# A change to a kernel

A Trainium2 kernel in raw Bass. Each change is traced through the code before it is run; then its result is given, and at the end why.

## The inputs

From the reference program:

~~~python
D_MODEL = 1024
BATCH = 1
SEQ = 256
DEPTH = 1
PLE_DIM = 256
NORM_EPS = 1e-6
NEG_INF = -1e30
N_BRANCH = 4
BRANCH_WIDTH = D_MODEL // 2
ATTN_BLOCK = 128
SWA_HEADS = 8
SWA_KV_HEADS = 2
SWA_HEAD_DIM = 64
SWA_WINDOW = 128
HGRN_HEADS = 4
HGRN_KEY_DIM = 128
HGRN_VAL_DIM = 128
HGRN_CHUNK = 32
HGRN_MIN_F = 1e-6
NSA_HEADS = 8
NSA_KV_HEADS = 2
NSA_HEAD_DIM = 64
NSA_CMP_LEN = 32
NSA_CMP_STRIDE = 16
NSA_CMP_HIDDEN = 256
NSA_SEL_LEN = 64
NSA_TOP_N = 16
NSA_WINDOW = 512
NSA_FORCE_SCORE = 1e6
SSM_HEADS = 8
SSM_HEAD_DIM = 64
SSM_GROUPS = 2
SSM_STATE = 64
SSM_CONV = 4
SSM_CHUNK = 64
SSM_INNER = SSM_HEADS * SSM_HEAD_DIM
SSM_CONV_DIM = SSM_INNER + 2 * SSM_GROUPS * SSM_STATE
MOE_GROUPS = 4
MOE_EXPERTS_PER_GROUP = 8
MOE_EXPERTS = MOE_GROUPS * MOE_EXPERTS_PER_GROUP
MOE_TOP_K = 2
MOE_FF = D_MODEL // 4
IN_WIDTH = sum(w for _, w in IN_SPLITS)
kernel_name = 'hybrid_parallel_swa_hgrn2_nsa_ssd_hmoe'
~~~

The reference program's inputs, by name, type and shape:

~~~text
x: float32 [1, 256, 1024]
p: float32 [1, 1, 256, 256]
w_in: float32 [1, 1024, 9504]
g_mix: float32 [1, 1024]
attn_sinks: float32 [1, 8]
hgrn_lower_bounds: float32 [1, 512]
hgrn_norm_g: float32 [1, 512]
nsa_pos_k: float32 [1, 32, 64]
nsa_pos_v: float32 [1, 32, 64]
nsa_cmp_w1_k: float32 [1, 2048, 256]
nsa_cmp_w2_k: float32 [1, 256, 64]
nsa_cmp_w1_v: float32 [1, 2048, 256]
nsa_cmp_w2_v: float32 [1, 256, 64]
ssm_conv_w: float32 [1, 4, 768]
ssm_conv_b: float32 [1, 768]
ssm_dt_bias: float32 [1, 8]
ssm_A_log: float32 [1, 8]
ssm_D: float32 [1, 8]
ssm_norm_g: float32 [1, 512]
w_branch: float32 [1, 4, 512, 1024]
w_out: float32 [1, 1024, 1024]
g_ffn: float32 [1, 1024]
w_router_grp: float32 [1, 1024, 4]
w_router_exp: float32 [1, 1024, 32]
w_exp_gate: float32 [1, 32, 1024, 256]
w_exp_up: float32 [1, 32, 1024, 256]
w_exp_down: float32 [1, 32, 256, 1024]
g_ple: float32 [1, 1024]
w_ple_gate: float32 [1, 1024, 1024]
w_ple_proj: float32 [1, 256, 1024]
g_final: float32 [1024]
~~~

## The kernel

This version passes the check below. Parts that the changes do not touch are left out, as marked.

~~~python
from contextlib import ExitStack
import concourse.bass as bass
import numpy as np
from concourse import mybir
F32 = mybir.dt.float32
ALU = mybir.AluOpType
ACT = mybir.ActivationFunctionType
X = mybir.AxisListType.X
P = 128
T = 256
QT = T // P
D = 1024
KD = D // P
HEADS, HD = 8, 64
CMP_LEN, CMP_STRIDE = 32, 16
N_CMP = (T - CMP_LEN) // CMP_STRIDE + 1
CMP_PAIRS = CMP_LEN // 2
# ... lines 18 to 23 stand in the diff
NEG = -1e30
GELU_A, GELU_B = 0.7978845608028654, 0.044715
# ... lines 26 to 38 stand in the diff
    i, j = np.arange(P)[:, None], np.arange(P)[None, :]
    c[:, C_ID:C_ID + P] = i == j
# ... lines 41 to 53 left out
    c[:, C_IOTA:C_BIAS] = np.arange(EXPERTS)[None, :]
    for h in range(HEADS):
        at = C_BIAS + h * 3 * P
# ... lines 57 to 62 stand in the diff
        self.sem, self.n = sem, 0
    def on(self, ins):
        ins.then_inc(self.sem, 1)
        self.n += 1
        return self.n
def hybrid_layer(nc, a):
    ctx = ExitStack()
    with ctx:
        def sb(name, n):
            return ctx.enter_context(nc.sbuf_tensor("s_" + name, [P, n], F32))
        def sem(name):
            return ctx.enter_context(nc.semaphore(name))
# ... lines 75 to 79 left out
        p_dram = a["p"][0, 0].rearrange("(q p) d -> p q d", p=P)
        ring = [sb(f"wslot{i}", SLOT) for i in range(SLOTS)]
# ... lines 82 to 88 stand in the diff
        q_swa, q_nsa = sb("q_swa", 1024), sb("q_nsa", 1024)
        kc_raw, vc_raw = sb("kc_raw", 512), sb("vc_raw", 512)
        gate_raw, dt_raw = sb("gate_raw", QT * 24), sb("dt_raw", QT * 8)
        z_seg = sb("z_seg", 1024)
        hq, hf, hi, hg = sb("hq", 1024), sb("hf", 1024), sb("hi", 1024), sb("hg", 1024)
# ... lines 94 to 99 stand in the diff
            v = small[:, so[0]:so[0] + n]
            so[0] += n
# ... lines 102 to 104 left out
        def wk(n, at=None):
# ... lines 106 to 111 left out
        ident = cst[:, C_ID:C_ID + P]
        tri64, blk64 = cst[:, C_TRI64:C_TRI64 + P], cst[:, C_BLK64:C_BLK64 + P]
        tri32 = cst[:, C_TRI32:C_TRI32 + P]
        cm32, cm64 = cst[:, C_CM32:C_CM32 + 4], cst[:, C_CM64:C_CM64 + 2]
        scan_keep = cst[:, C_SCAN:C_SCAN + T]
# ... lines 117 to 129 stand in the diff
        vcP = wk(480).rearrange("p (g l c) -> p g l c", g=2, l=CMP_PAIRS)
        hid = wk(256).rearrange("p (v h g c) -> p v h g c", v=2, h=2, g=2)
# ... lines 132 to 167 left out
        ps = ctx.enter_context(nc.psum_tensor("ps", [P, 8, 512], F32))
        ssq, ms, rms, rstd = sm(2), sm(2), sm(2), sm(2)
# ... lines 170 to 181 left out
        cdec = sm(16)
        sssq, sms, srms, srstd = sm(2), sm(2), sm(2), sm(2)
# ... lines 184 to 194 stand in the diff
        ld_x = [sem("ld_x0"), sem("ld_x1")]
        ld_moe, ld_p = sem("ld_moe"), sem("ld_p")
        ld_w = [sem(f"ld_w{i}") for i in range(SLOTS)]
        dve_step, act_step, pool_step = sem("dve_step"), sem("act_step"), sem("pool_step")
        ssq_done, ms_done, sqrt_done = sem("ssq_done"), sem("ms_done"), sem("sqrt_done")
        xn_done, xT_done, hT_done = sem("xn_done"), sem("xT_done"), sem("hT_done")
        vec_t, vec_ready, zeroed = sem("vec_t"), sem("vec_ready"), sem("zeroed")
        proj_done, seg_ready = sem("proj_done"), sem("seg_ready")
        scores_done, max_done, sink_ready = sem("scores_done"), sem("max_done"), sem("sink_ready")
        exp_done, prob_done = sem("exp_done"), sem("prob_done")
        pT_done, pT_copied, pv_done, y_copied = sem("pT_done"), sem("pT_copied"), sem("pv_done"), sem("y_copied")
        gate_tanh = sem("gate_tanh")
        cmp_in, cmp_hid, cmp_gel, cmp_tanh, cmp_hready = (
            sem("cmp_in"), sem("cmp_hid"), sem("cmp_gel"), sem("cmp_tanh"), sem("cmp_hready"))
        cmp_kv, cmp_kvc, cmp_sc, cmp_sub, cmp_exp, cmp_p, cmp_pT, cmp_pTc = (
            sem("cmp_kv"), sem("cmp_kvc"), sem("cmp_sc"), sem("cmp_sub"), sem("cmp_exp"), sem("cmp_p"),
            sem("cmp_pT"), sem("cmp_pTc"))
        h_arg, h_exp, h_f, h_log, hg_tanh = sem("h_arg"), sem("h_exp"), sem("h_f"), sem("h_log"), sem("hg_tanh")
        h_diff, h_e, h_ops = sem("h_diff"), sem("h_e"), sem("h_ops")
        h_A, h_Am, h_U, h_S, h_O, h_osb, h_iB, h_sq = (
            sem("h_A"), sem("h_Am"), sem("h_U"), sem("h_S"), sem("h_O"), sem("h_osb"), sem("h_iB"), sem("h_sq"))
        h_ms, h_rms, h_y, h_yT, h_yTc = sem("h_ms"), sem("h_rms"), sem("h_y"), sem("h_yT"), sem("h_yTc")
        dt_arg, dt_log, s_conv, s_tanh, s_silu = sem("dt_arg"), sem("dt_log"), sem("s_conv"), sem("s_tanh"), sem("s_silu")
        s_X, s_Xcopy, s_acs, s_dec, s_B, s_Larg, s_Lexp, s_L = (
            sem("s_X"), sem("s_Xcopy"), sem("s_acs"), sem("s_dec"), sem("s_B"), sem("s_Larg"), sem("s_Lexp"), sem("s_L"))
        s_Y, s_state, s_off, s_y, s_sq, s_ms, s_rms, s_n, s_yT, s_yTc = (
            sem("s_Y"), sem("s_state"), sem("s_off"), sem("s_y"), sem("s_sq"), sem("s_ms"), sem("s_rms"), sem("s_n"),
            sem("s_yT"), sem("s_yTc"))
# ... lines 223 to 230 stand in the diff
        def cols(c0, n):
            return [(0, KD * n, w_in[:, :, c0:c0 + n])]
        def pair_cols(c0):
            return [(g * HD, w_in[:, :, c0 + g * 256:c0 + (g + 1) * 256]) for g in range(2)]
        items = []
# ... lines 236 to 261 left out
        count = [0] * SLOTS
# ... lines 263 to 267 left out
        def arrived(eng, name):
            eng.wait_ge(ld_w[slot_of[name]], landed[name])
        GRP = []
        for half in range(2):
# ... lines 272 to 280 left out
        for half in range(2):
# ... lines 282 to 285 left out
        for nm in ("hi", "hg"):
            for q in range(2):
                GRP.append((nm, nm, 512, [("tokq", 0, 512, q)]))
        for k in range(3):
            GRP.append(("xbc", "xd", 776, [("feat", (2 * k + i) * P, P) for i in range(2)]))
# ... lines 291 to 303 stand in the diff
        gpen = rt[:, 104:112].rearrange("p (q n) -> p q n", q=2)
        iom = rt[:, 128:160]
        cand = rt[:, 160:224].rearrange("p (q n) -> p q n", q=2)
        vmask = rt[:, 224:288].rearrange("p (q n) -> p q n", q=2)
        oh1 = rt[:, 288:352].rearrange("p (q n) -> p q n", q=2)
        oh2 = rt[:, 352:416].rearrange("p (q n) -> p q n", q=2)
# ... lines 310 to 320 left out
        def _(sp):
            def load(i):
                name, parts, _, _ = items[i]
                if i >= SLOTS:
                    sp.wait_ge(items[i - SLOTS][2], items[i - SLOTS][3])
                for part in parts:
                    if part[0] in ("pairs", "plain"):
                        kind, width, (at, src) = part
                        wide = ring[i % SLOTS][:, 0:KD * width].rearrange("p (c n) -> p c n", c=KD)
                        if kind == "pairs":
                            for c in range(KD):
                                dst = wide[:, c, 0:512].rearrange("p (j h d) -> p j h d", j=4, h=2)[:, :, at // HD, :]
                                sp.dma_start(dst, src[:, c, :].rearrange("p (j d) -> p j d", j=4)).then_inc(ld_w[i % SLOTS], 16)
                        else:
                            sp.dma_start(wide[:, :, at:at + src.shape[2]], src).then_inc(ld_w[i % SLOTS], 16)
                        continue
                    at, n, src = part[:3]
                    p0 = part[3] if len(part) > 3 else 0
                    np_, c, w = src.shape
                    dst = ring[i % SLOTS][p0:p0 + np_, at:at + n].rearrange("p (c n) -> p c n", c=c)
                    sp.dma_start(dst, src).then_inc(ld_w[i % SLOTS], 16)
            def rows(at, src, n):
                sp.dma_start(vrows[at:at + n, :], src).then_inc(ld_vec, 16)
            for q in range(QT):
                sp.dma_start(xv[:, q, :], x_dram[:, q, :]).then_inc(ld_x[q], 16)
            sp.dma_start(cst[:, 0:C_BIAS], a["cst"][:, 0:C_BIAS]).then_inc(ld_cst, 16)
# ... lines 347 to 354 left out
            rows(V_PV, a["nsa_pos_v"][0].rearrange("(l m) d -> l (m d)", m=2), 16)
            load(0)
# ... lines 357 to 363 stand in the diff
                load(i)
            sp.wait_ge(s_yTc, 2)
# ... lines 366 to 400 stand in the diff
            sp.wait_ge(o_dma, 32)
        @block.tensor
        def _(pe):
            def mm(out, lhsT, rhs, start, stop):
                return pe.matmul(out, lhsT, rhs, start=start, stop=stop, skip_group_check=True)
            def norm_T(m):
                for k in range(4):
                    for i in range(2):
# ... lines 409 to 416 stand in the diff
            pe.transpose(ps[:, 6, 0:V_ALL], vrows[0:V_ALL, :], ident[0:V_ALL, 0:V_ALL]).then_inc(vec_t, 1)
            norm_T(0)
            def project(g):
                name, it, width, parts = GRP[g]
                bank = g % 2
                arrived(pe, it)
                if g == 0:
                    pe.wait_ge(hT_done, 4)
# ... lines 425 to 427 left out
                at = 0
# ... lines 429 to 486 left out
            def compress_hidden():
                pe.wait_ge(cmp_in, 2)
                pe.wait_ge(y_copied, 2)
                for v, (it, src) in enumerate((("w1k", kcP), ("w1v", vcP))):
                    arrived(pe, it)
                    w = weights(it, CMP_PAIRS, 256)
                    for hc in range(2):
                        at = 256 + (v * 2 + hc) * 2 * N_CMP
# ... lines 495 to 638 left out
            def merge_gate(i):
                n, k = ORDER[i // 4], i % 4
                it = f"g{n}{k // 2}"
# ... lines 642 to 697 left out
            for q in range(QT):
                for dh in range(2):
                    arrived(pe, f"wo{dh}")
                    if q == 0 and dh == 0:
                        pe.wait_ge(u_done, 16)
                    w = weights(f"wo{dh}", KD, 512)
                    for c in range(KD):
                        last = mm(ps[:, 4 + 2 * q + dh, :], uT[:, c * T + q * P:c * T + (q + 1) * P], w[:, c, :],
# ... lines 706 to 712 stand in the diff
                for c in range(KD):
                    last = mm(ps[:, 4, 64 * q:64 * q + 36], hTv[:, c, q * P:(q + 1) * P], wrv[:, c, :], c == 0, c == KD - 1)
            last.then_inc(rt_done, 1)
            pe.wait_ge(ld_p, 16)
            for k in range(2):
                for q in range(QT):
# ... lines 719 to 770 stand in the diff
                    for c in range(2):
                        last = mm(ps[:, 4 + 2 * q + dh, :], pv_[:, c, q * P:(q + 1) * P], w[:, c, dh * 512:(dh + 1) * 512],
                                  c == 0, c == 1)
            last.then_inc(ple_p, 1)
            norm_T(2)
# ... lines 776 to 782 stand in the diff
                    last.then_inc(ple_g, 1)
        @block.scalar
        def _(act):
            cp, A = act.copy, act.activation
            def square_root(m):
                for q in range(QT):
                    if m == 0:
                        act.wait_ge(ld_x[q], 16)
# ... lines 791 to 797 stand in the diff
                for q in range(QT):
# ... lines 799 to 801 left out
            def evac(g):
# ... lines 803 to 805 left out
                if name in ("kv_swa", "kv_slc", "kv_win"):
# ... lines 807 to 810 left out
                    cp(t[:, 512:768], b[:, 256:512]).then_inc(seg_ready, 1)
# ... lines 812 to 819 left out
                dst = {0: q_swa[:, 0:512], 1: q_swa[:, 512:1024], 3: gate_raw[:, :], 4: z_seg[:, 0:512],
# ... lines 821 to 836 left out
            def y_tile(s):
                tile, _, closes = tile_of(s)
                if closes:
                    act.wait_ge(pv_done, s + 1)
                    dst = (yT_a if tile < 4 else yT_c)[:, (tile % 4) * T:(tile % 4 + 1) * T]
# ... lines 842 to 900 left out
            def ssd_exp(q):
                act.wait_ge(s_Larg, q + 1)
                for g in range(2):
                    for c in range(2):
                        t = S_CHUNK * (c + 1) - 1
                        src = ps[HD * g:HD * (g + 1), 4 + g, t:512:P]
# ... lines 907 to 909 left out
            for i in range(16):
# ... lines 911 to 927 left out
                if i == 7:
# ... lines 929 to 938 left out
                    A(sdec, sdec, ACT.Exp).then_inc(s_dec, 1)
# ... lines 940 to 957 left out
            A(gexp, gexp, ACT.Exp).then_inc(rt_exp, 1)
            act.wait_ge(rt_d, 1)
# ... lines 960 to 977 stand in the diff
                    act.wait_ge(ple_g, 2 * dh + q + 1)
                    A(gth[q][:, :], ps[:, 2 * q + dh, :], ACT.Tanh, scale=0.5).then_inc(ple_tanh, 1)
                if dh == 0:
# ... lines 981 to 983 left out
        def _(dve):
            step = Count(dve_step)
            def dep(ins):
                step.on(ins)
                dve.wait_ge(dve_step, step.n)
            tt, ts, stt, cp = dve.tensor_tensor, dve.tensor_scalar, dve.scalar_tensor_tensor, dve.tensor_copy
            def norm(m):
                for q in range(QT):
                    dve.wait_ge(ssq_done, 2 * m + q + 1)
                    ts(ms[:, q:q + 1], ssq[:, q:q + 1], 1.0 / D, EPS, ALU.mult, ALU.add).then_inc(ms_done, 1)
# ... lines 994 to 1006 stand in the diff
            dve.wait_ge(vec_t, 1)
            dep(cp(vec[:, :], ps[:, 6, 0:V_ALL]))
            to_hT(0, vec[:, V_GMIX:V_GMIX + 8])
            dve.wait_ge(ld_small, 16 * 4)
            dep(ts(nsinks, sinks, -1.0, None, ALU.mult))
            ts(vgh, vec[:, V_GH:V_GH + 4], 0.5, None, ALU.mult)
            def slot_max(s):
                _, _, _, j, br = SLOT_LIST[s]
                dve.wait_ge(scores_done, s + 1)
                if s == 0:
                    dve.wait_ge(ld_bias, 16)
# ... lines 1018 to 1069 left out
            def compress_max():
                dve.wait_ge(cmp_sc, 1)
                dep(tt(cs, ps[:, 7, 256:496].rearrange("p (h q c) -> p h q c", h=8, q=2), cbias, ALU.add))
                cv = cs.rearrange("p h q c -> p (h q) c")
                dep(dve.tensor_reduce(cmx, cv, X, ALU.max, negate=True))
                tt(cv, cv, cmx[:, :, None].to_broadcast([P, 16, N_CMP]), ALU.add).then_inc(cmp_sub, 1)
            def compress_norm():
                dve.wait_ge(cmp_exp, 1)
                dve.wait_ge(zeroed, 1)
                cv = cs.rearrange("p h q c -> p (h q) c")
# ... lines 1080 to 1136 left out
            def hgrn_ops(h):
# ... lines 1138 to 1146 left out
                half = lambda v: v.rearrange("p (c a) -> p c a", c=H_NC)[:, :, 0:H_CHUNK // 2]
# ... lines 1148 to 1283 left out
            for i in range(16):
# ... lines 1285 to 1314 left out
                if i == 10:
                    ssd_y(1)
                    dve.wait_ge(s_sq, 2)
                    ts(sms, sssq, 1.0 / 512, EPS, ALU.mult, ALU.add).then_inc(s_ms, 1)
# ... lines 1319 to 1327 left out
            for n in range(4):
                dve.wait_ge(wo_done, n + 1)
# ... lines 1330 to 1338 stand in the diff
            L4, L32 = lv[:, :, 0:4], lv[:, :, 4:36]
            def b3(v, n):
                return v[:, :, None].to_broadcast([P, 2, n])
            def first_max(out, vals, top, n):
                dep(tt(cand[:, :, 0:n], vals, b3(top, n), ALU.is_equal))
# ... lines 1344 to 1353 left out
            dep(tt(v4, v4, gpen[:, :, :, None].to_broadcast([P, 2, GROUPS, EPG]), ALU.add))
            dep(dve.tensor_reduce(m1, vmask, X, ALU.max))
            first_max(oh1, vmask, m1, EXPERTS)
            dep(stt(vmask, oh1, -3e30, vmask, ALU.mult, ALU.add))
# ... lines 1358 to 1363 stand in the diff
            dve.wait_ge(rt_e, 1)
            dep(ts(w1, e21, 1.0, None, ALU.add))
            dep(dve.reciprocal(w1, w1))
            dep(tt(w1, w1, gw, ALU.mult))
            dep(tt(w2, w1, e21, ALU.mult))
# ... lines 1369 to 1401 stand in the diff
            for dh in range(2):
                for q in range(QT):
                    dve.wait_ge(ple_tanh, 2 * dh + q + 1)
# ... lines 1405 to 1407 left out
                    stt(c, b, 0.5, c, ALU.mult, ALU.add).then_inc(x4_done, 1)
# ... lines 1409 to 1453 left out
~~~

## The check

Each version is built for the chip and then run in the instruction-level simulator with its race detector on. The run must end, and the outputs must be finite and agree with the reference within bounds. A version can fail by a data race, a semaphore race, a deadlock, NaN or inf, wrong values, a read of memory that it has not written, or a refusal by the build. The simulator fills memory that was never written with NaN and refuses most reads of bytes that still belong to an earlier tile.

## Change 1, to the kernel above

~~~diff
--- before.py
+++ after.py
@@ -18,6 +18,9 @@
 H_HEADS, H_CHUNK, H_NC = 4, 32, T // 32
 S_CHUNK = 64
 GROUPS, EXPERTS, FF = 4, 32, 256
+CAP = 32
+QUADS = EXPERTS // 4
+MAX_OVER = 2 * T // (CAP + 1)
 EPG = EXPERTS // GROUPS
 PLE = 256
 EPS = 1e-6
@@ -26,13 +29,15 @@
 SWA_Q, SWA_KV, H_Q, H_F, H_I, H_G, NSA_Q = 0, 512, 768, 1280, 1792, 2304, 2816
 NSA_KV, NSA_GATE, SSM_Z, SSM_X, SSM_DT, MERGE = 3328, 4096, 4120, 4632, 5400, 5408
 SLOTS = 3
+SLOT_E = 3 * KD * FF
 SLOT = KD * 776
 C_ID, C_TRI64, C_BLK64, C_TRI32 = 0, 128, 256, 384
 C_CM32, C_CM64, C_SCAN, C_CBIAS = 512, 516, 518, 774
 C_CVALID = C_CBIAS + HEADS * QT * N_CMP
 C_IOTA = C_CVALID + QT * N_CMP
 C_BIAS = C_IOTA + EXPERTS
-C_ALL = C_BIAS + HEADS * 3 * P
+C_MOE = C_BIAS + HEADS * 3 * P
+C_ALL = C_MOE + 2 * P
 V_GMIX, V_GPLE, V_GH, V_GS, V_CB, V_CW, V_LB, V_PK, V_PV, V_ALL = 0, 8, 16, 20, 24, 30, 54, 58, 74, 90
 def shape_constants():
     c = np.zeros((P, C_ALL), np.float32)
@@ -57,6 +62,8 @@
         c[:, at:at + P] = np.where(j <= i, -slopes[h] * (i - j), NEG)
         c[:, at + P:at + 2 * P] = np.where(j > i, -slopes[h] * (i - j + P), NEG)
         c[:, at + 2 * P:at + 3 * P] = -slopes[h] * (i - j + P)
+    c[:, C_MOE:C_MOE + P] = i < j
+    c[:, C_MOE + P:C_ALL] = 1.0
     return c
 class Count:
     def __init__(self, sem):
@@ -82,7 +89,7 @@
         x = sb("x", QT * D)
         xn = sb("xn", QT * D)
         hT = sb("hT", KD * T)
-        cst = sb("cst", C_ALL)
+        cst = sb("cst", C_MOE)
         vrows = sb("vrows", P)
         vec = sb("vec", V_ALL)
         kv_swa, kv_slc, kv_win = sb("kv_swa", 768), sb("kv_slc", 768), sb("kv_win", 768)
@@ -94,6 +101,7 @@
         xbc = sb("xbc", 1536)
         yT_a, yT_c = sb("yT_a", 1024), sb("yT_c", 1024)
         small = sb("small", 512)
+        over = ctx.enter_context(nc.sbuf_tensor("s_over", [P, 16], mybir.dt.int32))
         work = sb("work", 8064)
         so = [0]
         def sm(n):
@@ -117,13 +125,13 @@
         cbias = cst[:, C_CBIAS:C_CVALID].rearrange("p (h q c) -> p h q c", h=HEADS, q=QT)
         cvalid = cst[:, C_CVALID:C_IOTA].rearrange("p (q c) -> p q c", q=QT)
         iota = cst[:, C_IOTA:C_BIAS]
-        bias = cst[:, C_BIAS:C_ALL].rearrange("p (g j b k) -> p g j b k", g=2, j=4, b=3)
+        bias = cst[:, C_BIAS:C_MOE].rearrange("p (g j b k) -> p g j b k", g=2, j=4, b=3)
         xv = x[:, :].rearrange("p (q d) -> p q d", q=QT)
         xnv = xn[:, :].rearrange("p (q d) -> p q d", q=QT)
         hTv = hT[:, :].rearrange("p (c t) -> p c t", c=KD)
         yT_b, yT_d = q_swa, q_nsa
         uT = cst[:, C_BIAS:C_BIAS + KD * T]
-        spare = cst[:, C_BIAS + KD * T:C_ALL]
+        spare = cst[:, C_BIAS + KD * T:C_MOE]
         sc = wk(768, 0).rearrange("p (u k) -> p u k", u=2)
         pT = wk(768).rearrange("p (u k) -> p u k", u=2)
         kcP = wk(480).rearrange("p (g l c) -> p g l c", g=2, l=CMP_PAIRS)
@@ -184,11 +192,18 @@
         assert so[0] <= 512, so[0]
         comb = z_seg[:, 0:QT * EXPERTS]
         wr = hq[:, 0:KD * 36]
-        actT = [hf[:, 0:512], hf[:, 512:1024]]
-        sil = [hi[:, 0:512], hi[:, 512:1024]]
+        gffn = hi[:, :]
+        ys = hi[:, :]
+        sil = [hf[:, 0:64], hf[:, 64:128]]
+        actT = [hf[:, 128:192], hf[:, 192:256]]
+        strict, ones = kv_slc[:, 0:P], kv_slc[:, P:2 * P]
+        gath = work[:, SLOT_E:SLOT_E + 1024].rearrange("p (c s) -> p c s", c=KD)
+        onehot = work[:, SLOT_E + 1024:SLOT_E + 1280]
+        onehot_w = work[:, SLOT_E + 1280:SLOT_E + 1536]
+        scat = work[:, SLOT_E + 1536:SLOT_E + 1792].rearrange("p (q t) -> p q t", q=QT)
+        f_sil, f_act = q_swa[:, 512:1024], q_nsa[:, 512:1024]
         rt = hg[:, :]
         gf = xbc[:, 0:1024]
-        gffn = z_seg[:, 64:72]
         pT_ple = q_nsa[:, 0:512]
         p_tok = q_swa[:, 0:512]
         ld_cmp, ld_vec, ld_cst, ld_bias, ld_small = sem("ld_cmp"), sem("ld_vec"), sem("ld_cst"), sem("ld_bias"), sem("ld_small")
@@ -223,8 +238,15 @@
         g_done, g_tanh, yp_done, u_done = sem("g_done"), sem("g_tanh"), sem("yp_done"), sem("u_done")
         wo_done, x2_done = sem("wo_done"), sem("x2_done")
         rt_done, rt_sub, rt_exp, rt_d, rt_e = sem("rt_done"), sem("rt_sub"), sem("rt_exp"), sem("rt_d"), sem("rt_e")
-        gu_done, silu_done, act_done, down_done, acc_free = (
-            sem("gu_done"), sem("silu_done"), sem("act_done"), sem("down_done"), sem("acc_free"))
+        gu_done, silu_done, act_done, down_done, sc_done, acc_done = (
+            sem("gu_done"), sem("silu_done"), sem("act_done"), sem("down_done"), sem("sc_done"), sem("acc_done"))
+        m_mask, m_pos, m_S, m_Sw, m_G, m_Gc, m_ST, m_STc, m_y = (
+            sem("m_mask"), sem("m_pos"), sem("m_S"), sem("m_Sw"), sem("m_G"), sem("m_Gc"), sem("m_ST"), sem("m_STc"),
+            sem("m_y"))
+        ld_e = [sem(f"ld_e{i}") for i in range(4)]
+        over_ready, ld_f, f_gu, f_silu, f_act_done, f_down, f_acc = (
+            sem("over_ready"), sem("ld_f"), sem("f_gu"), sem("f_silu"), sem("f_act"), sem("f_down"), sem("f_acc"))
+        x3_done = sem("x3_done")
         ple_T, ple_Tc, ple_p, ple_g, ple_tanh, x4_done = (
             sem("ple_T"), sem("ple_Tc"), sem("ple_p"), sem("ple_g"), sem("ple_tanh"), sem("x4_done"))
         out_done, o_dma = sem("out_done"), sem("o_dma")
@@ -291,13 +313,14 @@
         GRP.append(("dt", "xd", 776, [("tok", 768, 8)]))
         NG = len(GRP)
         assert NG == 24
-        def e_slot(e):
-            return (len(items) + e) % SLOTS
-        def e_landed(e):
-            return count[e_slot(e)] + 48 * (e // SLOTS + 1)
-        ple_slot = [e_slot(EXPERTS + k) for k in range(3)]
-        ple_landed = [e_landed(EXPERTS + k) - 32 for k in range(3)]
+        e_slot = [ring[(len(items) + k) % SLOTS] for k in range(SLOTS)] + [work]
         lg = rt[:, 0:72]
+        mask = rt[:, 416:480].rearrange("p (q n) -> p q n", q=2)
+        nmask = rt[:, 480:544].rearrange("p (q n) -> p q n", q=2)
+        posm = rt[:, 544:616].rearrange("p (q n) -> p q n", q=2)
+        comb_over = rt[:, 616:680].rearrange("p (q n) -> p q n", q=2)
+        cnt, isover, rank, over_f = rt[:, 680:712], rt[:, 712:744], rt[:, 744:776], rt[:, 776:792]
+        pick = q_swa[:, 512:512 + MAX_OVER * EXPERTS].rearrange("p (k e) -> p k e", k=MAX_OVER)
         gexp, gm, m1, m2, mn = rt[:, 72:80], rt[:, 80:82], rt[:, 82:84], rt[:, 84:86], rt[:, 86:88]
         gw, e21, w1, w2 = rt[:, 88:90], rt[:, 90:92], rt[:, 92:94], rt[:, 94:96]
         goh = rt[:, 96:104].rearrange("p (q n) -> p q n", q=2)
@@ -357,7 +380,7 @@
             for dst, src in ((sinks, "attn_sinks"), (alog, "ssm_A_log"), (dtb, "ssm_dt_bias"), (dskip, "ssm_D")):
                 sp.dma_start(dst, a[src][0].partition_broadcast(P)).then_inc(ld_small, 16)
             load(1)
-            sp.dma_start(cst[:, C_BIAS:C_ALL], a["cst"][:, C_BIAS:C_ALL]).then_inc(ld_bias, 16)
+            sp.dma_start(cst[:, C_BIAS:C_MOE], a["cst"][:, C_BIAS:C_MOE]).then_inc(ld_bias, 16)
             sp.dma_start(w2k, a["nsa_cmp_w2_k"][0].rearrange("(c p) d -> p c d", p=P)).then_inc(ld_cmp, 16)
             sp.dma_start(w2v, a["nsa_cmp_w2_v"][0].rearrange("(c p) d -> p c d", p=P)).then_inc(ld_cmp, 16)
             for i in range(2, len(items)):
@@ -366,35 +389,41 @@
             wrv = wr.rearrange("p (c n) -> p c n", c=KD)
             sp.dma_start(wrv[:, :, 0:GROUPS], a["w_router_grp"][0].rearrange("(p c) n -> p c n", c=KD)).then_inc(ld_moe, 16)
             sp.dma_start(wrv[:, :, GROUPS:36], a["w_router_exp"][0].rearrange("(p c) n -> p c n", c=KD)).then_inc(ld_moe, 16)
-            sp.dma_start(gffn, a["g_ffn"][0].rearrange("(p c) -> p c", c=KD)).then_inc(ld_moe, 16)
+            sp.dma_start(gffn, a["g_ffn"][0].partition_broadcast(P)).then_inc(ld_moe, 16)
+            sp.dma_start(kv_slc[:, 0:2 * P], a["cst"][:, C_MOE:C_ALL]).then_inc(ld_moe, 16)
             sp.dma_start(gf, a["g_final"].partition_broadcast(P)).then_inc(ld_moe, 16)
             sp.wait_ge(yp_done, 16)
             sp.dma_start(p_tok.rearrange("p (q n) -> p q n", q=2), p_dram).then_inc(ld_p, 16)
-            def load_expert(e, slot):
-                dst = ring[slot]
-                for at, src in ((0, w_gate), (2048, w_up), (4096, w_down)):
-                    sp.dma_start(dst[:, at:at + 2048], src[e]).then_inc(ld_w[slot], 16)
             w_gate = a["w_exp_gate"][0].rearrange("e (p c) n -> e p (c n)", c=KD)
             w_up = a["w_exp_up"][0].rearrange("e (p c) n -> e p (c n)", c=KD)
             w_down = a["w_exp_down"][0].rearrange("e (p c) n -> e p (c n)", c=2)
-            for e in range(SLOTS):
-                before = items[len(items) - SLOTS + e]
+            def load_expert(e, slot, arrived):
+                for at, src in ((0, w_gate), (2048, w_up), (4096, w_down)):
+                    sp.dma_start(slot[:, at:at + 2048], src[e]).then_inc(arrived, 16)
+            load_expert(3, e_slot[3], ld_e[3])
+            for k in range(SLOTS):
+                before = items[len(items) - SLOTS + k]
                 sp.wait_ge(before[2], before[3])
-                load_expert(e, e_slot(e))
-            with sp.Fori(0, 9) as it:
-                for k in range(SLOTS):
-                    sp.wait_ge(down_done, it * SLOTS + (k + 1))
-                    load_expert(bass.ds(it * SLOTS + (k + SLOTS), 1), e_slot(k))
-            for e in (30, 31):
-                sp.wait_ge(down_done, e - 2)
-                load_expert(e, e_slot(e))
+                load_expert(k, e_slot[k], ld_e[k])
+            with sp.Fori(1, QUADS) as it:
+                for k in range(4):
+                    sp.wait_ge(down_done, it * 4 + (k - 3))
+                    load_expert(bass.ds(it * 4 + k, 1), e_slot[k], ld_e[k])
             wp = a["w_ple_proj"][0].rearrange("(c p) n -> p c n", p=P)
             wg = a["w_ple_gate"][0].rearrange("(c p) n -> p c n", p=P)
             for k, src in enumerate((wp, wg[:, :, 0:512], wg[:, :, 512:1024])):
-                sp.wait_ge(down_done, 30 + k)
+                sp.wait_ge(down_done, EXPERTS - 3 + k)
                 n = src.shape[1] * src.shape[2]
-                sp.dma_start(ring[ple_slot[k]][:, 0:n].rearrange("p (c n) -> p c n", c=src.shape[1]), src)\
-                  .then_inc(ld_w[ple_slot[k]], 16)
+                sp.dma_start(e_slot[k][:, 0:n].rearrange("p (c n) -> p c n", c=src.shape[1]), src).then_inc(ld_e[k], 16)
+            sp.wait_ge(down_done, EXPERTS)
+            sp.wait_ge(over_ready, 1)
+            n_over = sp.value_load(over[0:1, 15:16], min_val=0, max_val=MAX_OVER)
+            with sp.If(n_over > 0):
+                with sp.Fori(0, MAX_OVER) as it:
+                    with sp.If(n_over > it):
+                        sp.wait_ge(f_acc, it + 1)
+                        e = sp.value_load(over[0:1, bass.ds(it, 1)], min_val=0, max_val=EXPERTS - 1)
+                        load_expert(bass.ds(e, 1), e_slot[3], ld_f)
             for q in range(QT):
                 sp.wait_ge(out_done, q + 1)
                 sp.dma_start(out_dram[:, q, :], xnv[:, q, :]).then_inc(o_dma, 16)
@@ -409,8 +438,8 @@
                         c = 2 * k + i
                         for q in range(QT):
                             pe.wait_ge(xn_done, 2 * m + q + 1)
-                            src = xnv[:, q, c:D:KD] if m == 1 else xnv[:, q, c * P:(c + 1) * P]
-                            last = pe.transpose(ps[:, k, (i * 2 + q) * P:(i * 2 + q + 1) * P], src, ident)
+                        src = xnv[:, q, c:D:KD] if m == 1 else xnv[:, q, c * P:(c + 1) * P]
+                        last = pe.transpose(ps[:, k, (i * 2 + q) * P:(i * 2 + q + 1) * P], src, ident)
                     last.then_inc(xT_done, 1)
             pe.wait_ge(ld_vec, 16 * 9)
             pe.wait_ge(ld_cst, 16)
@@ -706,7 +735,7 @@
                                   c == 0, c == KD - 1)
                     last.then_inc(wo_done, 1)
             norm_T(1)
-            pe.wait_ge(ld_moe, 16 * 4)
+            pe.wait_ge(ld_moe, 16 * 5)
             pe.wait_ge(hT_done, 8)
             wrv = wr.rearrange("p (c n) -> p c n", c=KD)
             for q in range(QT):
@@ -719,52 +748,118 @@
                     last = pe.transpose(ps[:, 5, (2 * k + q) * P:(2 * k + q + 1) * P],
                                         p_tok[:, q * PLE + k * P:q * PLE + (k + 1) * P], ident)
             last.then_inc(ple_T, 1)
-            def gate_up(e, slot, sets, ready):
-                ready(e)
-                w = ring[slot]
+            pe.wait_ge(m_mask, 1)
+            mm(ps[:, 4, 0:32], strict, mask[:, 0, :], True, True)
+            mm(ps[:, 4, 32:64], strict, mask[:, 1, :], True, False)
+            mm(ps[:, 4, 32:64], ones, mask[:, 0, :], False, True)
+            mm(ps[:, 4, 64:96], ones, mask[:, 0, :], True, False)
+            mm(ps[:, 4, 64:96], ones, mask[:, 1, :], False, True).then_inc(m_pos, 1)
+            def gather(k, first=False):
+                pe.wait_ge(m_S, k + 1)
+                if not first:
+                    pe.wait_ge(m_Gc, k)
+                for c in range(KD):
+                    for q in range(QT):
+                        last = mm(ps[:, 4 + c // 4, (c % 4) * P:(c % 4 + 1) * P], xnv[:, q, c:D:KD],
+                                  onehot[:, q * P:(q + 1) * P], q == 0, q == 1)
+                last.then_inc(m_G, 1)
+            def scatter_matrix(k, first=False):
+                pe.wait_ge(m_Sw, k + 1)
+                if not first:
+                    pe.wait_ge(acc_done, k * 2)
+                for q in range(QT):
+                    last = pe.transpose(ps[:, 6, q * P:(q + 1) * P], onehot_w[:, q * P:(q + 1) * P], ident)
+                last.then_inc(m_ST, 1)
+            def gate_up(it, i, first=False):
+                pe.wait_ge(ld_e[i], it * 48 + 48)
+                if i == 0:
+                    pe.wait_ge(m_Gc, it + 1)
+                if not (first and i < 2):
+                    pe.wait_ge(act_done, it * 4 + (i - 1))
+                w = e_slot[i]
                 for b in range(2):
                     wv = w[:, b * 2048:(b + 1) * 2048].rearrange("p (c n) -> p c n", c=KD)
                     for j in range(2):
+                        at = b * 64 + j * 32
                         for c in range(KD):
-                            last = mm(ps[:, 2 * sets + b, j * T:(j + 1) * T], wv[:, c, j:FF:2], hTv[:, c, :],
+                            last = mm(ps[:, i % 2, at:at + CAP], wv[:, c, j:FF:2], gath[:, c, CAP * i:CAP * (i + 1)],
                                       c == 0, c == KD - 1)
                 last.then_inc(gu_done, 1)
-            def down(e, slot, sets):
-                pe.wait_ge(act_done, e + 1)
-                pe.wait_ge(acc_free, e + 1)
-                wv = ring[slot][:, 4096:6144].rearrange("p (j n) -> p j n", j=2)
-                av = actT[sets].rearrange("p (j t) -> p j t", j=2)
-                for q in range(QT):
-                    for dh in range(2):
-                        for j in range(2):
-                            last = mm(ps[:, 4 + 2 * q + dh, :], av[:, j, q * P:(q + 1) * P],
-                                      wv[:, j, dh * 512:(dh + 1) * 512], j == 0, j == 1)
+            def down(it, i):
+                pe.wait_ge(act_done, it * 4 + (i + 1))
+                wv = e_slot[i][:, 4096:6144].rearrange("p (j n) -> p j n", j=2)
+                for dh in range(2):
+                    for j in range(2):
+                        last = mm(ps[CAP * i:CAP * (i + 1), 2 + dh, :], actT[i % 2][:, j * CAP:(j + 1) * CAP],
+                                  wv[:, j, dh * 512:(dh + 1) * 512], j == 0, j == 1)
                 last.then_inc(down_done, 1)
-            def first(e):
-                pe.wait_ge(ld_w[e_slot(e)], e_landed(e))
-            gate_up(0, e_slot(0), 0, first)
-            with pe.Fori(0, 5) as it:
-                for k in range(6):
-                    def ready(e, k=k):
-                        n = k + 1
-                        pe.wait_ge(ld_w[e_slot(n)], it * 96 + e_landed(n))
-                        if n >= 2:
-                            pe.wait_ge(act_done, it * 6 + (n - 1))
-                        else:
-                            pe.wait_ge(acc_free, it * 6 + 1)
-                    gate_up(None, e_slot(k + 1), (k + 1) % 2, ready)
-                    down(it * 6 + k, e_slot(k), k % 2)
-            def last_ready(e):
-                pe.wait_ge(ld_w[e_slot(e)], e_landed(e))
-                pe.wait_ge(act_done, e - 1)
-            gate_up(31, e_slot(31), 1, last_ready)
-            down(30, e_slot(30), 0)
-            down(31, e_slot(31), 1)
-            arrived_ple = lambda k: pe.wait_ge(ld_w[ple_slot[k]], ple_landed[k])
+            def scatter(k, q):
+                if q == 0:
+                    pe.wait_ge(m_y, k + 1)
+                    pe.wait_ge(m_STc, k + 1)
+                else:
+                    pe.wait_ge(acc_done, k * 2 + 1)
+                for dh in range(2):
+                    last = mm(ps[:, 6 + dh, :], scat[:, q, :], ys[:, dh * 512:(dh + 1) * 512], True, True)
+                last.then_inc(sc_done, 1)
+            gather(0, first=True)
+            gate_up(0, 0, first=True)
+            gate_up(0, 1, first=True)
+            down(0, 0)
+            gate_up(0, 2)
+            down(0, 1)
+            gate_up(0, 3)
+            gather(1)
+            scatter_matrix(0, first=True)
+            down(0, 2)
+            def group(it, last_group=False):
+                gate_up(it, 0)
+                down(it - 1, 3)
+                gate_up(it, 1)
+                scatter(it - 1, 0)
+                down(it, 0)
+                gate_up(it, 2)
+                scatter(it - 1, 1)
+                down(it, 1)
+                gate_up(it, 3)
+                if not last_group:
+                    gather(it + 1)
+                scatter_matrix(it)
+                down(it, 2)
+            with pe.Fori(1, QUADS - 1) as it:
+                group(it)
+            group(QUADS - 1, last_group=True)
+            down(QUADS - 1, 3)
+            scatter(QUADS - 1, 0)
+            scatter(QUADS - 1, 1)
+            pe.wait_ge(over_ready, 1)
+            n_over = pe.value_load(over[0:1, 15:16], min_val=0, max_val=MAX_OVER)
+            with pe.If(n_over > 0):
+                with pe.Fori(0, MAX_OVER) as it:
+                    with pe.If(n_over > it):
+                        pe.wait_ge(ld_f, it * 48 + 48)
+                        for b in range(2):
+                            wv = e_slot[3][:, b * 2048:(b + 1) * 2048].rearrange("p (c n) -> p c n", c=KD)
+                            for j in range(2):
+                                for c in range(KD):
+                                    last = mm(ps[:, b, j * T:(j + 1) * T], wv[:, c, j:FF:2], hTv[:, c, :],
+                                              c == 0, c == KD - 1)
+                        last.then_inc(f_gu, 1)
+                        pe.wait_ge(f_act_done, it + 1)
+                        wv = e_slot[3][:, 4096:6144].rearrange("p (j n) -> p j n", j=2)
+                        av = f_act.rearrange("p (j t) -> p j t", j=2)
+                        for q in range(QT):
+                            for dh in range(2):
+                                for j in range(2):
+                                    last = mm(ps[:, 4 + 2 * q + dh, :], av[:, j, q * P:(q + 1) * P],
+                                              wv[:, j, dh * 512:(dh + 1) * 512], j == 0, j == 1)
+                        last.then_inc(f_down, 1)
+            def arrived_ple(k):
+                pe.wait_ge(ld_e[k], 48 * QUADS + 16)
             arrived_ple(0)
             pe.wait_ge(ple_Tc, 1)
-            pe.wait_ge(acc_free, 33)
-            w = ring[ple_slot[0]][:, 0:2048].rearrange("p (c n) -> p c n", c=2)
+            pe.wait_ge(x3_done, 1)
+            w = e_slot[0][:, 0:2048].rearrange("p (c n) -> p c n", c=2)
             pv_ = pT_ple.rearrange("p (c t) -> p c t", c=2)
             for q in range(QT):
                 for dh in range(2):
@@ -776,7 +871,7 @@
             pe.wait_ge(hT_done, 12)
             for dh in range(2):
                 arrived_ple(1 + dh)
-                w = ring[ple_slot[1 + dh]][:, 0:4096].rearrange("p (c n) -> p c n", c=KD)
+                w = e_slot[1 + dh][:, 0:4096].rearrange("p (c n) -> p c n", c=KD)
                 for q in range(QT):
                     for c in range(KD):
                         last = mm(ps[:, 2 * q + dh, :], hTv[:, c, q * P:(q + 1) * P], w[:, c, :], c == 0, c == KD - 1)
@@ -791,7 +886,7 @@
                     elif m == 1:
                         act.wait_ge(x2_done, 2 * (q + 1))
                     elif m == 2:
-                        act.wait_ge(acc_free, 33)
+                        act.wait_ge(x3_done, 1)
                     else:
                         act.wait_ge(x4_done, 4)
                     A(xnv[:, q, :], xv[:, q, :], ACT.Square, accum_out=ssq[:, q:q + 1]).then_inc(ssq_done, 1)
@@ -960,18 +1055,41 @@
             A(e21, e21, ACT.Exp).then_inc(rt_e, 1)
             act.wait_ge(ple_T, 1)
             cp(pT_ple, ps[:, 5, :]).then_inc(ple_Tc, 1)
-            def silu(e, b, waits):
-                waits()
-                A(sil[b], ps[:, 2 * b, :], ACT.Silu).then_inc(silu_done, 1)
-            def silu_ready(e, used):
-                act.wait_ge(gu_done, e)
-                if used is not None:
-                    act.wait_ge(act_done, used)
-            silu(0, 0, lambda: silu_ready(1, None))
-            silu(1, 1, lambda: silu_ready(2, None))
-            with act.Fori(1, 16) as it:
-                for k in range(2):
-                    silu(None, k, lambda k=k: silu_ready(it * 2 + (k + 1), it * 2 + (k - 1)))
+            def tokens(k):
+                act.wait_ge(m_G, k + 1)
+                for half in range(2):
+                    last = cp(gath[:, 4 * half:4 * half + 4, :], ps[:, 4 + half, :].rearrange("p (c s) -> p c s", c=4))
+                last.then_inc(m_Gc, 1)
+            def outputs(k):
+                act.wait_ge(down_done, k * 4 + 4)
+                for dh in range(2):
+                    last = cp(ys[:, dh * 512:(dh + 1) * 512], ps[:, 2 + dh, :])
+                last.then_inc(m_y, 1)
+            def silu(it, i):
+                act.wait_ge(gu_done, it * 4 + (i + 1))
+                A(sil[i % 2], ps[:, i % 2, 0:64], ACT.Silu).then_inc(silu_done, 1)
+            tokens(0)
+            for i in range(4):
+                silu(0, i)
+            tokens(1)
+            def group(it, last_group=False):
+                silu(it, 0)
+                outputs(it - 1)
+                for i in range(1, 4):
+                    silu(it, i)
+                if not last_group:
+                    tokens(it + 1)
+            with act.Fori(1, QUADS - 1) as it:
+                group(it)
+            group(QUADS - 1, last_group=True)
+            outputs(QUADS - 1)
+            act.wait_ge(over_ready, 1)
+            n_over = act.value_load(over[0:1, 15:16], min_val=0, max_val=MAX_OVER)
+            with act.If(n_over > 0):
+                with act.Fori(0, MAX_OVER) as it:
+                    with act.If(n_over > it):
+                        act.wait_ge(f_gu, it + 1)
+                        A(f_sil, ps[:, 0, :], ACT.Silu).then_inc(f_silu, 1)
             square_root(2)
             for dh in range(2):
                 for q in range(QT):
@@ -994,13 +1112,18 @@
                 for q in range(QT):
                     dve.wait_ge(sqrt_done, 2 * m + q + 1)
                     dep(dve.reciprocal(rstd[:, q:q + 1], rms[:, q:q + 1]))
-                    if m < 3:
+                    if m == 1:
+                        stt(xnv[:, q, :], xv[:, q, :], rstd[:, q:q + 1], gffn, ALU.mult, ALU.mult).then_inc(xn_done, 1)
+                    elif m < 3:
                         ts(xnv[:, q, :], xv[:, q, :], rstd[:, q:q + 1], None, ALU.mult).then_inc(xn_done, 1)
                     else:
                         stt(xnv[:, q, :], xv[:, q, :], rstd[:, q:q + 1], gf, ALU.mult, ALU.mult).then_inc(out_done, 1)
             def to_hT(m, gain):
                 for k in range(4):
                     dve.wait_ge(xT_done, 4 * m + k + 1)
+                    if gain is None:
+                        cp(hTv[:, 2 * k:2 * k + 2, :], ps[:, k, :].rearrange("p (c t) -> p c t", c=2)).then_inc(hT_done, 1)
+                        continue
                     tt(hTv[:, 2 * k:2 * k + 2, :], ps[:, k, :].rearrange("p (c t) -> p c t", c=2),
                        gain[:, 2 * k:2 * k + 2, None].to_broadcast([P, 2, T]), ALU.mult).then_inc(hT_done, 1)
             norm(0)
@@ -1330,9 +1453,9 @@
                 c = x[:, n * 512:(n + 1) * 512]
                 stt(c, ps[:, 4 + n, :], 0.5, c, ALU.mult, ALU.add).then_inc(x2_done, 1)
             dve.wait_ge(x2_done, 4)
+            dve.wait_ge(ld_moe, 16 * 5)
             norm(1)
-            dve.wait_ge(ld_moe, 16 * 4)
-            to_hT(1, gffn)
+            to_hT(1, None)
             dve.wait_ge(rt_done, 1)
             lv = lg.rearrange("p (q n) -> p q n", q=2)
             dep(cp(lv, ps[:, 4, 0:128].rearrange("p (q n) -> p q n", q=2)[:, :, 0:36]))
@@ -1358,6 +1481,9 @@
             dep(dve.tensor_reduce(m2, vmask, X, ALU.max))
             tt(e21, m2, m1, ALU.subtract).then_inc(rt_d, 1)
             first_max(oh2, vmask, m2, EXPERTS)
+            tt(mask, oh1, oh2, ALU.add).then_inc(m_mask, 1)
+            dve.wait_ge(m_mask, 1)
+            dep(ts(nmask, mask, -1000.0, 1000.0, ALU.mult, ALU.add))
             dve.wait_ge(rt_exp, 1)
             dep(dve.tensor_reduce(gw, gexp.rearrange("p (q n) -> p q n", q=2), X, ALU.add))
             dep(dve.reciprocal(gw, gw))
@@ -1369,33 +1495,83 @@
             dep(tt(oh1, oh1, b3(w1, EXPERTS), ALU.mult))
             dep(tt(oh2, oh2, b3(w2, EXPERTS), ALU.mult))
             cv = comb.rearrange("p (q e) -> p q e", q=2)
-            tt(cv, oh1, oh2, ALU.add).then_inc(acc_free, 1)
-            def expert_act(b, wait):
-                wait()
-                tt(actT[b], sil[b], ps[:, 2 * b + 1, :], ALU.mult).then_inc(act_done, 1)
-            def accumulate(e, w, wait):
-                wait()
-                for q in range(QT):
-                    for dh in range(2):
-                        c = xv[:, q, dh * 512:(dh + 1) * 512]
-                        last = stt(c, ps[:, 4 + 2 * q + dh, :], w(q), c, ALU.mult, ALU.add)
-                last.then_inc(acc_free, 1)
-            def at(sem_, v):
-                return lambda: dve.wait_ge(sem_, v)
-            def acc_wait(v):
-                def f():
-                    dve.wait_ge(down_done, v)
-                    dve.wait_ge(acc_free, v)
-                return f
-            expert_act(0, at(silu_done, 1))
-            with dve.Fori(0, 15) as it:
-                for k in range(2):
-                    expert_act((k + 1) % 2, at(silu_done, it * 2 + (k + 2)))
-                    accumulate(None, lambda q, k=k: cv[:, q, bass.ds(it * 2 + k, 1)], acc_wait(it * 2 + (k + 1)))
-            expert_act(1, at(silu_done, 32))
-            for e in (30, 31):
-                accumulate(e, lambda q, e=e: cv[:, q, e:e + 1], acc_wait(e + 1))
-            dve.wait_ge(acc_free, 33)
+            dep(tt(cv, oh1, oh2, ALU.add))
+            dve.wait_ge(m_pos, 1)
+            dve.memset(posm[:, :, EXPERTS:36], 1000.0)
+            dep(tt(posm[:, :, 0:EXPERTS], ps[:, 4, 0:64].rearrange("p (q e) -> p q e", q=2), nmask, ALU.add))
+            dep(cp(cnt, ps[:, 4, 64:96]))
+            def one_hot(k):
+                out = onehot.rearrange("p (q i s) -> p q i s", q=2, i=4)
+                tt(out, iota[:, None, None, :].to_broadcast([P, 2, 4, CAP]),
+                   posm[:, :, bass.ds(k * 4, 4), None].to_broadcast([P, 2, 4, CAP]), ALU.is_equal).then_inc(m_S, 1)
+            def one_hot_weights(k):
+                dve.wait_ge(m_S, k + 1)
+                tt(onehot_w.rearrange("p (q i s) -> p q i s", q=2, i=4), onehot.rearrange("p (q i s) -> p q i s", q=2, i=4),
+                   cv[:, :, bass.ds(k * 4, 4), None].to_broadcast([P, 2, 4, CAP]), ALU.mult).then_inc(m_Sw, 1)
+            def copy_scatter_matrix(k):
+                dve.wait_ge(m_ST, k + 1)
+                cp(scat, ps[:, 6, 0:256].rearrange("p (q t) -> p q t", q=2)).then_inc(m_STc, 1)
+            def expert_act(it, i):
+                dve.wait_ge(silu_done, it * 4 + (i + 1))
+                tt(actT[i % 2], sil[i % 2], ps[:, i % 2, 64:128], ALU.mult).then_inc(act_done, 1)
+            def accumulate(k, q):
+                dve.wait_ge(sc_done, k * 2 + (q + 1))
+                c = xv[:, q, :].rearrange("p (a n) -> p a n", a=2)
+                tt(c, c, ps[:, 6:8, :], ALU.add).then_inc(acc_done, 1)
+            one_hot(0)
+            one_hot_weights(0)
+            dve.wait_ge(m_G, 1)
+            one_hot(1)
+            dep(stt(comb_over, posm[:, :, 0:EXPERTS], float(CAP), cv, ALU.is_ge, ALU.mult))
+            dep(ts(isover, cnt, float(CAP), None, ALU.is_gt))
+            dep(dve.tensor_tensor_scan(rank, ones[:, 0:EXPERTS], isover, 0.0, ALU.mult, ALU.add))
+            dep(tt(pick, rank[:, None, :].to_broadcast([P, MAX_OVER, EXPERTS]),
+                   iota[:, 1:MAX_OVER + 1, None].to_broadcast([P, MAX_OVER, EXPERTS]), ALU.is_equal))
+            dep(tt(pick, pick, isover[:, None, :].to_broadcast([P, MAX_OVER, EXPERTS]), ALU.mult))
+            dep(tt(pick, pick, iota[:, None, :].to_broadcast([P, MAX_OVER, EXPERTS]), ALU.mult))
+            dve.tensor_reduce(over_f[:, 0:MAX_OVER], pick, X, ALU.add)
+            dep(cp(over_f[:, 15:16], rank[:, EXPERTS - 1:EXPERTS]))
+            cp(over[:, :], over_f).then_inc(over_ready, 1)
+            for i in range(4):
+                expert_act(0, i)
+            copy_scatter_matrix(0)
+            one_hot_weights(1)
+            dve.wait_ge(m_G, 2)
+            one_hot(2)
+            def group(it, last_group=False):
+                expert_act(it, 0)
+                expert_act(it, 1)
+                accumulate(it - 1, 0)
+                expert_act(it, 2)
+                accumulate(it - 1, 1)
+                expert_act(it, 3)
+                copy_scatter_matrix(it)
+                if not last_group:
+                    one_hot_weights(it + 1)
+                    dve.wait_ge(m_G, it + 2)
+                    one_hot(it + 2)
+            with dve.Fori(1, QUADS - 1) as it:
+                group(it)
+            group(QUADS - 1, last_group=True)
+            accumulate(QUADS - 1, 0)
+            accumulate(QUADS - 1, 1)
+            dve.wait_ge(over_ready, 1)
+            dve.memset(over_f[:, 0:1], 0.0).then_inc(f_acc, 1)
+            n_over = dve.value_load(over[0:1, 15:16], min_val=0, max_val=MAX_OVER)
+            with dve.If(n_over > 0):
+                with dve.Fori(0, MAX_OVER) as it:
+                    with dve.If(n_over > it):
+                        e = dve.value_load(over[0:1, bass.ds(it, 1)], min_val=0, max_val=EXPERTS - 1)
+                        dve.wait_ge(f_silu, it + 1)
+                        tt(f_act, f_sil, ps[:, 1, :], ALU.mult).then_inc(f_act_done, 1)
+                        dve.wait_ge(f_down, it + 1)
+                        dve.wait_ge(f_acc, it + 1)
+                        for q in range(QT):
+                            for dh in range(2):
+                                c = xv[:, q, dh * 512:(dh + 1) * 512]
+                                last = stt(c, ps[:, 4 + 2 * q + dh, :], comb_over[:, q, bass.ds(e, 1)], c, ALU.mult, ALU.add)
+                        last.then_inc(f_acc, 1)
+            dve.memset(over_f[:, 0:1], 0.0).then_inc(x3_done, 1)
             norm(2)
             to_hT(2, vec[:, V_GPLE:V_GPLE + 8])
             dve.wait_ge(ple_p, 1)
~~~

### Trace

**Step 1. Hunks in order.**
- Constants: `CAP = 32`, `QUADS = 8`, `MAX_OVER = 2*256//33 = 15`, `SLOT_E = 6144`. `C_MOE` takes the old `C_ALL`, and the DRAM constant grows by 256 columns (strict triangle, ones).
- SBUF: `cst` is sized `C_MOE`, and `over` is a new [P,16] int32. `bias` and `spare` end at `C_MOE`.
- Views: `gffn` and `ys` on `hi`; `sil` and `actT` on `hf`; `strict` and `ones` on `kv_slc`; `gath`, `onehot`, `onehot_w` and `scat` in `work`; `f_sil` and `pick` in `q_swa`; `f_act` in `q_nsa`.
- Semaphores: the `m_*`, `ld_e`, `f_*`, `sc_done`, `acc_done`, `over_ready` and `x3_done` names replace `acc_free`.
- `rt` gains `mask`, `nmask`, `posm`, `comb_over`, `cnt` and others up to column 792.
- SP: `gffn` is broadcast, one more `ld_moe` load is added, experts load in fours, and an overflow loop is added.
- PE `norm_T`: `src` and `transpose` change indentation; banks 0 to 3, `xT_done`.
- PE: `ld_moe` waits for 80. Position matmuls use bank 4, gather banks 4 and 5, gate/up banks 0 and 1, down banks 2 and 3, the scatter matrix bank 6, and scatter banks 6 and 7. An overflow path follows.
- ACT: `x3_done`, `tokens`, `outputs`, a smaller `silu`, overflow silu.
- DVE: gain inside norm 1, a plain copy in `to_hT(1, None)`, masks, one-hots, accumulation, overflow.

**Step 2. Space and widths.**
`cst` keeps its old width because `C_MOE = C_BIAS + HEADS*3*P`. `over` adds 64 bytes per partition. In `work`, `scat` ends at 6144 + 1792 = 7936, below 8064. A ring slot holds 8*776 = 6208 columns and an expert needs 6144. `pick` needs 15*32 = 480, below the 512 columns left in `q_swa`. `rt` ends at 792, below 1024. Space closes here.

**Step 3. The gain move.**
`hTv` for m = 1 holds channel p*8+c, from `xnv[:, q, c:D:KD]`. The gain now multiplies by column in `stt(xnv[:, q, :], xv[:, q, :], rstd[:, q:q + 1], gffn, ...)`, before the transpose, so the product is the same. `dve.wait_ge(ld_moe, 16 * 5)` now precedes `norm(1)`. The five increments are two router loads, `gffn`, the two matrices and `gf`, which total 80.

**Step 4. `norm_T`, run by hand.**
The new text is
`for q in range(QT):`
`    pe.wait_ge(xn_done, 2 * m + q + 1)`
and then, at the column of `for q`, `src = xnv[:, q, ...]` and `last = pe.transpose(ps[:, k, (i * 2 + q) * P:(i * 2 + q + 1) * P], src, ident)`.
Is the transpose still issued for both q? Python leaves q = 1 after the loop. For m = 0, k = 0:
- i = 0, c = 0: waits for 1 and 2, then one transpose into columns 128:256 of bank 0.
- i = 1, c = 1: waits, then one transpose into columns 384:512 of bank 0.
- `last.then_inc(xT_done, 1)` makes `xT_done` 1.

The middle trip k = 2 covers c = 4 and 5, writing only 128:256 and 384:512 of bank 2. The last trip k = 3 does the same in bank 3 with c = 6 and 7. Eight transposes are issued where sixteen are needed. Columns 0:128 and 256:384 of banks 0 to 3, the first 128 tokens, get nothing.

**Step 5. Who else could have written those columns?**
Before `norm_T(0)`, the printed PE code only transposes `vrows` into `ps[:, 6, 0:V_ALL]`, bank 6. `project(0)` waits for `hT_done` at 4, so it follows all four `to_hT(0)` operations. ScalarE evacuations wait on projections. Lines 170 to 181 of the views are omitted, but they sit among allocations, and the visible start of the PE stream fills none of these columns. The Trainium skill's PSUM page says that data persists from an earlier kernel on silicon; the simulator here gives NaN for memory that was never written.

**Step 6. The reader.**
DVE runs `norm(0)`, takes the vector transpose, then `to_hT(0, vec[:, V_GMIX:V_GMIX + 8])`. At k = 0 it waits for `xT_done >= 1`, which is met, and issues `tt(hTv[:, 0:2, :], ps[:, 0, :]...` over all 512 columns. With layout (c t), t = 0..127 of both channels are columns 0:128 and 256:384. Half of the operand was never written. No wait blocks it, because the semaphore counts per bank and not per transpose. This follows to a failure on every schedule, before any projection.

**Step 7. Remaining places: bank 5 at the first gather.**
ACT issues `A(e21, e21, ACT.Exp).then_inc(rt_e, 1)`, then waits for `ple_T` and does `cp(pT_ple, ps[:, 5, :]).then_inc(ple_Tc, 1)`. `gather(0, first=True)` waits only for `m_S >= 1`, and writes bank 5 for c = 4 to 7. Does `m_S` cover the copy? DVE's last wait on ACT before `one_hot(0)` is `rt_e`, which comes before the copy, and its `m_pos` wait comes from PE. PE waits for `ple_Tc` only much later. So the bank 5 read and the gather write have no ordering, which is a second fault, a possible race late in the kernel. The removed `down` waited on `act_done`, which followed a silu issued behind the copy; that order is gone for the gather.

**Step 8. Steady expert loop.**
For it = 1, `gate_up(1,0)` waits for `ld_e[0] >= 96`, `m_Gc >= 2` and `act_done >= 3`. DVE reaches `act_done` 4 in the prologue. `down(0,3)` needs 4. `outputs(0)` waits for `down_done >= 4`, and `down(1,0)` comes after `scatter(0,0)`, which waits for `m_y >= 1`, so banks 2 and 3 are read first. `scatter(0,1)` waits for `acc_done >= 1`. `scatter_matrix(1)` waits for `acc_done >= 2`, matching two increments per group. The last Fori trip, it = 6, calls `one_hot(8)`, reading `posm` columns 32:36, filled by `memset(..., 1000.0)`. `gather(7)` waits for `m_S >= 8`, supplied by `one_hot(7)`. No cycle appears.

**Step 9. Overflow and operands.**
`f_acc` starts at 1 from the `memset`, so SP's `it + 1` is met at trip 0. `over_f` columns 0:15 and 15 are written before the cast copy. `down` outputs start at partitions 0, 32, 64 and 96, legal column tile starts. `one_hot_weights` reads `cv`, finished by `dep`. Nothing here comes earlier than step 6.

**Step 10. Weighing.**
The bank 5 race lies after routing. The missing q = 0 transposes are certain and met at the first `to_hT`. The forecast is a read of PSUM that was never written; if the simulator lets the read through, the same bytes appear as NaN.

Verdict before the run: it reads memory that it has not written, or goes out of bounds (chance of passing: 2 in 100).

### Result

The version read memory that it had not written, or went out of bounds.

~~~text
RuntimeError: Attempt to read data for psum tensor ps (id: 1) accessed memory that's partially uninitialized
~~~

## Trying a fix

Steps 4 and 6 found it: `ps` is partially uninitialized because `to_hT(0)` reads all 512 columns of bank 0 and `norm_T` filled only 128:256 and 384:512. The transpose returns inside the `q` loop. Step 7's race over bank 5 is closed by `ple_Tc` before the gather.

~~~diff
--- before.py
+++ after.py
@@ -439,6 +439,6 @@
                         for q in range(QT):
                             pe.wait_ge(xn_done, 2 * m + q + 1)
-                        src = xnv[:, q, c:D:KD] if m == 1 else xnv[:, q, c * P:(c + 1) * P]
-                        last = pe.transpose(ps[:, k, (i * 2 + q) * P:(i * 2 + q + 1) * P], src, ident)
+                            src = xnv[:, q, c:D:KD] if m == 1 else xnv[:, q, c * P:(c + 1) * P]
+                            last = pe.transpose(ps[:, k, (i * 2 + q) * P:(i * 2 + q + 1) * P], src, ident)
                     last.then_inc(xT_done, 1)
             pe.wait_ge(ld_vec, 16 * 9)
@@ -803,4 +803,5 @@
                     last = mm(ps[:, 6 + dh, :], scat[:, q, :], ys[:, dh * 512:(dh + 1) * 512], True, True)
                 last.then_inc(sc_done, 1)
+            pe.wait_ge(ple_Tc, 1)
             gather(0, first=True)
             gate_up(0, 0, first=True)
~~~

Sixteen transposes per `norm_T` call fill banks 0 to 3, four before each `xT_done` increment. The added wait cannot close a cycle: `ple_T` is raised earlier on the same PE stream, and ScalarE copies without needing the gather. No count or space changes. What remains is a fault that the first stop hid, such as reuse of `work` or `kv_slc` ahead of a reader in left-out lines. Chance of passing: 85 in 100.

The patched version failed with a data race.

~~~text
RaceCondition: Single-core race (core 0)
WRITE(s_work) without proper synchronization with prior op READ(s_work) which is DVE instruction #437, but this WRITE is only synchronized with DVE instructions through #436.
Prior Instruction I-3783 : DVE TensorTensor wait:S[m_S]>=1 out=[dt.float32@s_work_set+7424:[[8064, 128], [1, 256]]] in=[dt.float32@s_work_set+7168:[[8064, 128], [1, 256]], dt.float32@s_z_seg_set:[[1024, 128], [32, 2], [1, 4], [0, 32]]] op=AluOpType.mult  update:S[m_Sw]++1
Current Instruction I-3785 : DVE TensorTensor wait:S[m_G]>=1 out=[dt.float32@s_work_set+7168:[[8064, 128], [1, 256]]] in=[dt.float32@s_cst_set+1044:[[4148, 128], [0, 2], [0, 4], [1, 32]], dt.float32@s_hg_set+548:[[1024, 128], [36, 2], [1, 4], [0, 32]]] op=AluOpType.is_equal  update:S[m_S]++1
  Fil
~~~

### A second try, on top of the first

The first fault is gone: the run now passes every `norm_T` read and reaches a race that the first stop hid. `one_hot_weights(0)`, the READ numbered 437, reads `onehot` at `work` column 7168 and raises `m_Sw`. `one_hot(1)` rewrites those columns after waiting only for `m_G` at 1. That count follows `m_S` at 1, hence `one_hot(0)`, numbered 436; queue order does not count as completion here. The message is cut at `Fil`. Before `one_hot(k)`, DVE must wait for `m_Sw` at k: 1, 2, and `it + 2` in `group`. The change brought these lines in. The same slip stands at the last `memset` of `over_f`: without an overflow expert nothing orders it after the `memset` that raises `f_acc`, so it needs `f_acc` at 1.

~~~diff
--- before.py
+++ after.py
@@ -1523,4 +1523,5 @@
             one_hot_weights(0)
             dve.wait_ge(m_G, 1)
+            dve.wait_ge(m_Sw, 1)
             one_hot(1)
             dep(stt(comb_over, posm[:, :, 0:EXPERTS], float(CAP), cv, ALU.is_ge, ALU.mult))
@@ -1539,4 +1540,5 @@
             one_hot_weights(1)
             dve.wait_ge(m_G, 2)
+            dve.wait_ge(m_Sw, 2)
             one_hot(2)
             def group(it, last_group=False):
@@ -1551,4 +1553,5 @@
                     one_hot_weights(it + 1)
                     dve.wait_ge(m_G, it + 2)
+                    dve.wait_ge(m_Sw, it + 2)
                     one_hot(it + 2)
             with dve.Fori(1, QUADS - 1) as it:
@@ -1573,4 +1576,5 @@
                                 last = stt(c, ps[:, 4 + 2 * q + dh, :], comb_over[:, q, bass.ds(e, 1)], c, ALU.mult, ALU.add)
                         last.then_inc(f_acc, 1)
+            dve.wait_ge(f_acc, 1)
             dve.memset(over_f[:, 0:1], 0.0).then_inc(x3_done, 1)
             norm(2)
~~~

Each added wait asks for a count that DVE's own earlier instructions raise: weights 0 to `it + 1` give `m_Sw` at `it + 2`, and the first `memset` gives `f_acc` at 1. No deadlock or uncounted increment follows. The other buffers reused in the expert loop are ordered through PE and ScalarE. The remaining risk is a later reuse of `work` whose earlier readers are in left-out lines. Chance of passing: 80 in 100.

The patched version passed the check.

The pass bears out the re-indented transposes and the `m_Sw` waits, which cure both reported faults; it was not run on a chip. The `ple_Tc` and `f_acc` waits were not tested alone. Given up is any overlap of the first gather with the copy of `ple_T`'s result. A claim of the second try is false: "the run now passes every `norm_T` read". The reported write is `one_hot(1)`, ahead of `norm(2)`, so `norm_T(2)` still lay ahead. Another, "No deadlock or uncounted increment follows", holds in its second half only without an overflow expert: with one, the new wait for `f_acc` at 1 leaves the increments of the overflow trips uncounted. They are safe, because `dve.wait_ge(f_acc, it + 1)` orders each of them after the first increment, which the wait counts.

## Why change 1 failed

The deciding rule is the checker's, given under "The check": a read of PSUM that was never written is refused. Before the change, both lines stood inside the `q` loop, so each increment of `xT_done` followed four transposes that filled the bank. The semaphore still fires once per bank when only two are issued, so it cannot hold the reader back.

The second fault rests on the race detector's rule: a compute instruction's write needs a wait or an explicit drain that covers the last compute instruction that reads the same bytes, even when both are DVE instructions. A wait that reaches only an earlier DVE instruction does not.

A chip would be harmed by the first fault too. The Trainium skill's PSUM page says that a kernel starts with whatever the previous one left, or 0.0 in a fresh process, so `hT` for the first 128 tokens would be wrong (not run). Whether a chip would be harmed by the second fault is not shown by any run here.

The trace in hindsight. The forecast was right. Step 4 decided it by running the loop by hand, and step 6 found the reader. The result agrees with step 5, which had argued partly from omitted lines that nothing else filled those columns, though the message names no columns. Step 7's second fault, the bank 5 copy against `gather(0, first=True)`, was closed in the first try by `pe.wait_ge(ple_Tc, 1)`; no run shows it failing. Step 8 looked for cycles and counted waits, but passed over the overwrite of `onehot` by `one_hot` without a wait on `m_Sw`, which the next run reported as a race. Step 9 passed over the second `memset` of `over_f[:, 0:1]`. The patched version orders it, but whether it would have been reported is not run.

To carry over. When a change re-indents lines in a nested loop, count the instructions issued per trip against the columns that the reader covers, since a semaphore raised once per bank will not show that half the writes are missing. When it adds a buffer that one engine reads and then rewrites, check that a wait covers the last read.
